# A change to a kernel

A Trainium2 kernel in raw Bass. Each change is traced through the code before it is run; then its result is given, and at the end why.

## The inputs

From the reference program:

~~~python
D_MODEL = 1024
BATCH = 1
SEQ = 2048
DEPTH = 1
DEC_BATCH = 1
DEC_SEQ = 64
PAST_LEN = 128
CHUNK = 64
MIX_WIDTH = D_MODEL
ATTN_WIDTH = MIX_WIDTH // 2
POOL_WIDTH = MIX_WIDTH - ATTN_WIDTH
HEAD_DIM = 64
N_HEADS = ATTN_WIDTH // HEAD_DIM
POOL_WINDOWS = (2, 4, 8, 16)
N_POOL_GROUPS = len(POOL_WINDOWS)
POOL_GROUP = POOL_WIDTH // N_POOL_GROUPS
POOL_HIST = max(POOL_WINDOWS) - 1
Q_BLOCK = 128
EPS = 1e-6
IN_COLS = 4 * ATTN_WIDTH + N_HEADS + 2 * POOL_WIDTH
kernel_name = "fox_pool_hybrid_stream_step"
_drawn_inputs = setup_inputs
def setup_inputs(seed: int = 0) -> dict:
    key = jax.random.key(seed)
    ks = jax.random.split(key, 20)
    f32 = jnp.float32
    D = D_MODEL
    nrm = lambda k, s: jax.random.normal(k, s, f32)
    return {
        "x_prompt": nrm(ks[0], (BATCH, SEQ, D)),
        "x_sample": nrm(ks[1], (DEC_BATCH, DEC_SEQ, D)),
        "c_prompt": nrm(ks[2], (BATCH, D)),
        "c_sample": nrm(ks[3], (DEC_BATCH, D)),
        "cache_k": nrm(ks[4], (DEPTH, DEC_BATCH, PAST_LEN, N_HEADS, HEAD_DIM)),
        "cache_v": nrm(ks[5], (DEPTH, DEC_BATCH, PAST_LEN, N_HEADS, HEAD_DIM)),
        "cache_logf": jax.nn.log_sigmoid(nrm(ks[6], (DEPTH, DEC_BATCH, PAST_LEN, N_HEADS)) + 2.0),
        "state_pool": nrm(ks[7], (DEPTH, DEC_BATCH, POOL_HIST, POOL_WIDTH)),
        "norm_g": 1.0 + 0.05 * nrm(ks[8], (DEPTH, D)),
        "w_ada": 0.3 * D ** -0.5 * nrm(ks[9], (DEPTH, D, 3 * D)),
        "b_ada": 0.02 * nrm(ks[10], (DEPTH, 3 * D)),
        "w_in": D ** -0.5 * nrm(ks[11], (DEPTH, D, IN_COLS)),
        "b_f": 0.1 * nrm(ks[12], (DEPTH, N_HEADS)),
        "w_pool": POOL_GROUP ** -0.5 * nrm(ks[13], (DEPTH, N_POOL_GROUPS, POOL_GROUP, POOL_GROUP)),
        "pool_scale": 1.0 + 0.1 * nrm(ks[14], (DEPTH, POOL_WIDTH)),
        "w_out": MIX_WIDTH ** -0.5 * nrm(ks[15], (DEPTH, MIX_WIDTH, D)),
        "final_g": 1.0 + 0.05 * nrm(ks[16], (D,)),
    }
def setup_inputs(seed=0):
    import zlib
    import numpy as np
    out = dict(_drawn_inputs(seed))
    spreads = {}
    factors = {'cache_k': 8.0, 'cache_v': 8.0, 'cache_logf': 8.0, 'state_pool': 8.0, 'pool_scale': 7.873}
    for name, (base, spread) in spreads.items():
        noise = np.random.default_rng([zlib.crc32(name.encode()), seed]).standard_normal(out[name].shape)
        drawn = base * np.exp(spread * noise) if base else spread * noise
        out[name] = __import__('jax').numpy.asarray(drawn.astype(out[name].dtype))
    for name, factor in factors.items():
        out[name] = (out[name] * factor).astype(out[name].dtype)
    return out
~~~

## The kernel

This version passes the check below. Parts that the changes do not touch are left out, as marked.

~~~python
from contextlib import ExitStack
import concourse.bass as bass
from concourse import mybir
F32 = mybir.dt.float32
F32R = mybir.dt.float32r
BF16 = mybir.dt.bfloat16
ALU = mybir.AluOpType
ACT = mybir.ActivationFunctionType
AX = mybir.AxisListType.X
P = 128
D = 1024
KT = D // P
SEQ = 2048
DEC = 64
# ... lines 15 to 20 left out
HIST = 15
# ... lines 22 to 24 left out
NQ = SEQ // P
EPS = 1e-6
# ... lines 27 to 34 left out
class Scope(ExitStack):
# ... lines 36 to 42 left out
    def sem(self, name):
        return self.enter_context(self.nc.semaphore(f"{self.tag}_{name}"))
def raw(x):
    return x.bitcast(F32)
# ... lines 47 to 55 left out
        self.c0, self.n = CHUNKS[c]
# ... lines 57 to 63 left out
NT = NQ + 1
# ... lines 65 to 69 left out
ACC_RING, M_RING, F_RING, ROW_RING, HL_RING, D_RING = 5, 3, 2, 2, 2, 2
# ... lines 71 to 131 left out
def load_qk(sp, dram, bufs, h, landed, which=range(QK_PARTS)):
# ... lines 133 to 141 left out
    for n in which:
        dst, src = parts[n]
        sp.dma_start(raw(dst), src).then_inc(landed, 16)
def stage_project(nc, io, keep, dram):
# ... lines 146 to 150 left out
    with Scope(nc, "prj") as s:
# ... lines 152 to 170 left out
        with Scope(nc, "val") as a:
# ... lines 172 to 174 left out
            junk = a.sb("junk", [P, D], BF16)
# ... lines 176 to 191 left out
        acc = [s.ps(f"acc{n}", [P, 512]) for n in range(ACC_RING)]
# ... lines 193 to 201 left out
        x_in = [s.sem(f"x_in{n}") for n in range(2)]
# ... lines 203 to 213 left out
        cols, ident = keep["cols"], keep["ident"]
# ... lines 215 to 218 left out
        QUAD = [slice(32 * n, 32 * n + 2) for n in range(4)]
# ... lines 220 to 225 left out
        GATE_SLOT = (GATE_AT + 2) % 2
# ... lines 227 to 305 left out
        def _(sp):
# ... lines 307 to 340 left out
            for kind, x in PROJECT_EVENTS:
# ... lines 342 to 392 left out
                elif kind == "tails":
                    use = ROW_USES["tails", x]
                    m_wait(sp, m_free, ("tails", x), 1)
                    dst = io["pool_prompt"][0, 0] if x == 0 else io["pool_sample"][0, 0]
# ... lines 397 to 431 left out
        def _(pe):
            def turn(t):
# ... lines 434 to 441 left out
                for k in range(KT):
                    mm = pe.transpose(xps[b][:, k * P:k * P + n], xn[t % 2][0:n, k * P:(k + 1) * P], ident[0:n, 0:n])
                mm.then_inc(xturn, 1)
            def gate():
                pe.wait_ge(g_in, 64)
                pe.wait_ge(hf_ok, KT * (GATE_AT + 1))
                for k in range(KT):
                    for n in range(4):
                        cs = slice(n * 256, (n + 1) * 256)
                        mm = pe.matmul(xps[GATE_SLOT][QUAD[n], cs], pair[:, k, :], graw[:, k, cs],
                                       start=(k == 0), stop=(k == KT - 1))
                mm.then_inc(g_full, 1)
            def value(t):
# ... lines 455 to 459 left out
                for h, w, split in ((hhi, vhi_w, w_hi), (hhi, vlo_w, w_lo), (hlo, vhi_w, w_lo)):
                    if h is hlo:
                        pe.wait_ge(lo_ok, t + 1)
                    for k in range(KT):
                        if t == 0:
                            pe.wait_ge(split, k + 1 if h is hhi else KT)
                        for half, (a0, a1) in enumerate(V_HALF):
                            mm = pe.matmul(vps[t % 2][0:n, half, 0:a1 - a0], h[:, k, ts], w[:, k, a0:a1],
# ... lines 468 to 473 left out
            for k in range(KT):
                pe.wait_ge(ada_in[k], 16)
                for n in range(4):
                    mm = pe.matmul(ada[n][QUAD[n], :], pair[:, k, :], slab[:, k, n * 512:(n + 1) * 512],
# ... lines 478 to 482 left out
            for n in range(2 * KT):
                q = n // 4
                mm = pe.transpose(ada[q][:, n % 4 * 2:n % 4 * 2 + 2], mrow[q][:, n % 4 * P:(n % 4 + 1) * P], ident[QUAD[q], QUAD[q]])
# ... lines 486 to 492 left out
            for kind, x in PROJECT_EVENTS:
# ... lines 494 to 497 left out
                if kind == "chunk":
# ... lines 499 to 509 left out
                    for k in range(KT):
                        pe.matmul(out, w[0][:, k, :], hhi[:, k, cs], start=(k == 0), stop=False)
                        pe.matmul(out, w[1][:, k, :], hhi[:, k, cs], start=False, stop=False)
                        mm = pe.matmul(out, w[0][:, k, :], hlo[:, k, cs], start=False, stop=(k == KT - 1))
                    mm.then_inc(full, 1)
                elif kind == "cache":
# ... lines 516 to 518 left out
                    for g in range(PAIRS):
                        mm = pe.transpose(bank[:, g * P:(g + 1) * P], src[:, g * P:(g + 1) * P], ident[:, :])
                    mm.then_inc(m_done, 1)
                elif kind == "state":
                    pe.wait_ge(sp_in, 16)
                    src = of[F_USES["state"].slot]
                    for g in range(GROUPS):
                        mm = pe.transpose(bank[:, 16 * g:16 * g + HIST], src[0:HIST, g * P:(g + 1) * P], ident[0:HIST, 0:HIST])
                    mm.then_inc(m_done, 1)
                elif kind == "f_sum":
                    pe.wait_ge(f_ok, 2)
                    NF = NQ * HEADS
                    for out, l, c in ((bank[:, 0:NF], lf[:, 0:NQ, :].rearrange("p t h -> p h t"), cum[:, 0:NQ, :].rearrange("p t h -> p h t")),
                                      (bank[:, NF:NF + 2 * HEADS], lf[:, NQ:NQ + 2, :], cum[:, NQ:NQ + 2, :])):
                        pe.matmul(out, tri[:, :], l, start=True, stop=False)
                        mm = pe.matmul(out, one[:, :], c, start=False, stop=True)
# ... lines 535 to 539 left out
                elif kind == "k_rows":
                    pe.wait_ge(kf_ok, K_CHUNKS.index(x.i) + 1)
                    src = of[F_USES[x.i].slot]
                    for b, (o, n) in enumerate(k_blocks(x)):
                        mm = pe.transpose(bank[0:n, b * P:(b + 1) * P], src[:, o:o + n], ident[:, :])
# ... lines 545 to 553 left out
                elif kind == "tails":
                    pe.wait_ge(d_ok, NP * GROUPS)
                    for g in range(GROUPS):
                        mm = pe.transpose(bank[0:HIST, g * P:(g + 1) * P], utail[:, x, g, :], ident[:, :])
                    mm.then_inc(m_done, 1)
        @block.scalar
        def _(act):
# ... lines 561 to 649 left out
            for kind, x in PROJECT_EVENTS:
# ... lines 651 to 685 left out
                elif kind == "cache":
# ... lines 687 to 690 left out
                    act.activation(ohi[use.slot][:, :], mps[M_USES["cache", 0].slot][:, :], ACT.Copy).then_inc(z_hi, 1)
                elif kind == "f_turn":
# ... lines 693 to 695 left out
                    act.activation(fhi[:, 0, :], bank[:, 0:P], ACT.Copy).then_inc(f_hi, 1)
                    act.activation(fhi[0:2 * HEADS, 1, :], bank[0:2 * HEADS, P:2 * P], ACT.Copy).then_inc(f_hi, 1)
                elif kind == "z":
# ... lines 699 to 701 left out
                    act.activation(ohi[use.slot][:, 0:w], row[ROW_USES["z", x].slot][:, 0:w], ACT.Copy).then_inc(z_hi, 1)
        @block.vector
        def _(dve):
            def stats(t):
                n = rows_of(t)
                r = [st[0:n, i, t:t + 1] for i in range(6)]
                dve.wait_ge(sq, t + 1)
                dve.tensor_scalar(r[1], r[0], 1.0 / D, EPS, ALU.mult, ALU.add).then_inc(var, 1)
                dve.wait_ge(var, 2 * t + 1)
                dve.reciprocal(r[2], r[1]).then_inc(var, 1)
                dve.wait_ge(rs, t + 1)
                dve.tensor_scalar(r[4], r[3], r[3], r[1], ALU.mult, ALU.mult).then_inc(nr, 1)
                dve.wait_ge(nr, 3 * t + 1)
                dve.tensor_scalar(r[5], r[4], -0.5, 1.5, ALU.mult, ALU.add).then_inc(nr, 1)
                dve.wait_ge(nr, 3 * t + 2)
                dve.tensor_scalar(r[5], r[5], r[3], None, ALU.mult).then_inc(nr, 1)
            def modulate(t):
                n = rows_of(t)
                which = 0 if t < NQ else 1
# ... lines 721 to 724 left out
                for k in range(KT):
                    dve.tensor_scalar(hf[:, t % 2, k * P:k * P + n], src[:, k * P:k * P + n],
                                      keep["scale"][:, k, which:which + 1], keep["shift"][:, k, which:which + 1],
                                      ALU.mult, ALU.add).then_inc(hf_ok, 1)
            def lows(t):
# ... lines 730 to 732 left out
                if t >= 0:
                    last = dve.tensor_tensor(fx[0:n, :, t], vps[t % 2][0:n, 0, HALF:HALF + HEADS], bfb[0:n, :], ALU.add)
                if t == NT - 1:
                    last.then_inc(f_step, 1)
                for d, x, hi in zip(split_slots(t, False), heads(src), split_slots(t, True)):
                    last = dve.tensor_tensor(d[0:n], x, raw(hi[0:n]), ALU.subtract)
                last.then_inc(vlo_ok, 1)
            def pool_part(g, p):
# ... lines 741 to 756 left out
                while n < win_n:
                    dst = bufs[0]
# ... lines 759 to 772 left out
                dve.tensor_tensor(dlo[i % D_RING][:, 0:w], d, raw(dhi[i % D_RING][:, 0:w]), ALU.subtract).then_inc(d_ok, 1)
# ... lines 774 to 777 left out
            dve.tensor_copy(cols[:, :], ada[0][:, 0:NROWS]).then_inc(cols_ok, 1)
            dve.wait_ge(cols_ok, 1)
            dve.tensor_scalar(one_b[:, :], cols[:, ROW_B + KT:ROW_B + 2 * KT], 1.0, None, ALU.add).then_inc(ab, 1)
# ... lines 781 to 788 left out
            for n, (dst, bias) in enumerate(((keep["scale"], one_b[:, :]), (keep["shift"], cols[:, ROW_B:ROW_B + KT]))):
                for q in range(2):
                    ks = slice(4 * q, 4 * q + 4)
                    dve.tensor_tensor(dst[:, ks, :], ada[2 - 2 * n + q][:, 0:KT].rearrange("p (k w) -> p k w", w=2),
                                      bias[:, ks].unsqueeze(2).broadcast_to([P, 4, 2]), ALU.add).then_inc(ab, 1)
            dve.wait_ge(ab, 5)
            dve.tensor_tensor(keep["scale"][:, :, :], keep["scale"][:, :, :],
                              cols[:, ROW_G:ROW_G + KT].unsqueeze(2).broadcast_to(wide), ALU.mult).then_inc(ab, 1)
            dve.wait_ge(ab, 6)
            modulate(0)
            for k in range(KT):
                dve.wait_ge(w_hi, k + 1)
                dve.tensor_tensor(vlo_w[:, k, :], vraw[:, k, :], raw(vhi_w[:, k, :]), ALU.subtract).then_inc(w_lo, 1)
# ... lines 802 to 805 left out
            for t in range(NT):
                if t == GATE_AT:
                    dve.wait_ge(g_full, 1)
                    dve.wait_ge(gb_in, 64)
                    for n in range(4):
                        dve.tensor_tensor(grow[n], xps[GATE_SLOT][QUAD[n], n * 256:(n + 1) * 256], gate_b[n], ALU.add).then_inc(g_ok, 1)
# ... lines 812 to 844 left out
            for kind, x in PROJECT_EVENTS:
                if kind == "chunk" and x.tile.split:
                    use = HL_USES[x.i]
                    dve.wait_ge(split_hi, SPLIT_CHUNKS.index(x.i) + 1)
                    dve.scalar_tensor_tensor(out=olo[use.slot][:, 0:x.n], in0=acc[x.i % ACC_RING][:, 0:x.n],
                                             scalar=SCALE if x.tile.kind == "Q" else 1.0, in1=raw(ohi[use.slot][:, 0:x.n]),
                                             op0=ALU.mult, op1=ALU.subtract).then_inc(free_d, 1)
# ... lines 852 to 863 left out
                elif kind == "f_turn":
                    bank = mps[M_USES["f_turn", 0].slot]
                    dve.wait_ge(f_hi, 2)
                    for n, ps in ((0, slice(0, P)), (1, slice(0, 2 * HEADS))):
                        src, hi = bank[ps, n * P:(n + 1) * P], raw(fhi[ps, n, :])
                        dve.tensor_scalar(fr[ps, 1, n, :], hi, -1.0, None, ALU.mult).then_inc(f_part, 1)
                        dve.tensor_tensor(fr[ps, 0, n, :], src, hi, ALU.subtract).then_inc(f_part, 1)
                        last = dve.scalar_tensor_tensor(out=fr[ps, 2, n, :], in0=src, scalar=-1.0, in1=hi, op0=ALU.mult, op1=ALU.add)
# ... lines 872 to 883 left out
                elif kind == "pool":
                    if x == (0, 0):
# ... lines 886 to 890 left out
                        dve.tensor_tensor(wplo[:, :, :], wp, raw(wphi[:, :, :]), ALU.subtract).then_inc(wp_ok, 1)
                        dve.wait_ge(wp_ok, 2)
                    pool_part(*x)
                elif kind == "z":
# ... lines 895 to 905 left out
                    dve.scalar_tensor_tensor(out=zf, in0=mps[M_USES[key].slot][:, 0:w], scalar=cols[:, ROW_PS + g:ROW_PS + g + 1],
                                             in1=gsc[:, p0:p0 + w], op0=ALU.mult, op1=ALU.mult).then_inc(m_free, 1)
                    dve.wait_ge(z_hi, 2 + g * NP + p)
                    dve.tensor_tensor(olo[hl.slot][:, 0:w], zf, raw(ohi[hl.slot][:, 0:w]), ALU.subtract).then_inc(z_lo, 1)
# ... lines 910 to 930 left out
        self.step, self.c, self.row, self.m, self.part, self.w0, self.n = step, c, row, m, part, w0, n
# ... lines 932 to 939 left out
        self.step, self.q0, self.width, self.cols = step, q0, width, slice(q0, q0 + width)
# ... lines 941 to 955 left out
def plan(st):
# ... lines 957 to 975 left out
    for n, u in enumerate(st.units):
# ... lines 977 to 987 left out
LAST_PIECE = {u.i: max(p.i for p in u.step.pieces if p.c == u.c and (p.row == NQ) == u.dec and p.w0 <= u.w0) for u in UNITS}
ROW_END = {(b.step.index, b.row): b.i for b in BLOCKS if b.last}
NEVER = 1 << 40
class Plan:
    PRIORITY = {"PE": ("turn", "score", "value"), "ACT": ("out", "high", "exp", "w_high"), "DVE": ("low", "add", "score", "den", "w_low")}
    def __init__(self):
# ... lines 994 to 997 left out
        self.tables = {"turn": UNITS, "value": UNITS, "high": UNITS, "low": UNITS, "out": OUTS, "add": OUTS, "exp": PIECES, "den": STEPS,
# ... lines 999 to 1003 left out
    def ready(self, engine, kind, x):
        at = self.at
        if kind == "turn":
            return max(at("exp", LAST_PIECE[x.i]), at("low", x.i - T_RING))
        if kind == "value":
            return max(at("low", x.i), at("add", x.out.i - O_RING) if x.first else 0, self.arrived(x, x.c))
# ... lines 1010 to 1017 left out
        if kind == "out":
            return max(at("value", x.last_unit.i), at("add", x.i - O_RING))
        if kind == "low":
            return at("high", x.i)
        if kind == "add":
# ... lines 1023 to 1028 left out
    def cost(self, engine, kind, x):
# ... lines 1030 to 1042 left out
        return (165 if kind == "score" and x.last else 65) + 207 * (x.width if kind == "add" else x.n) // 200, 130
# ... lines 1044 to 1066 left out
def stage_finish(nc, io, keep, dram):
    KQ = DH + 4
    NB, NU, NO = len(BLOCKS), len(UNITS), len(OUTS)
    with Scope(nc, "att") as s:
        o_raw, o_lo = keep["o_raw"], keep["o_lo"]
        with Scope(nc, "ohi") as a:
            o_hi = a.sb("w", [P, KT, D], F32R)
# ... lines 1074 to 1076 left out
        with Scope(nc, "gat") as a:
            gate = a.sb("gate", [P, 2, D])
            st_ = a.sb("st", [P, 6, NT])
        vt = [s.sb(f"vt{e}", [P, NQ + 2, P], F32R) for e in range(2)]
        SIZES = (4 * 512 + 4 * 1024 + DEC + PAST, 4 * 1536, 4 * SEQ)
        ARENA = SIZES[0] + SIZES[2]
        with Scope(nc, "zin") as a:
            zh = [a.sb(f"zh{n}", [P, KT, P], F32R) for n in range(2)]
            zl = [a.sb(f"zl{n}", [P, KT, P], F32R) for n in range(2)]
            xr = a.sb("xr", [P, 2, D])
            a.sb("gap", [P, ARENA - SIZES[2] - 6 * D])
            y = a.sb("y", [P, 2, D])
            o = a.sb("o", [P, 2, D])
            fg = a.sb("fg", [P, D])
            junk = a.sb("junk", [P, D], BF16)
# ... lines 1092 to 1098 left out
        tmp = s.sb("tmp", [P, 2, 512])
# ... lines 1100 to 1106 left out
        ops = [s.ps(f"ops{n}", [P, 512]) for n in range(O_RING)]
        qk_in = [s.sem(f"qk_in{e}") for e in range(2)]
        v_in = [s.sem(f"v_in{e}") for e in range(2)]
        names = ("s_full", "s_free", "row_ok", "exp_ok", "t_full", "hi_ok", "lo_ok", "val_ok", "low_out", "out_ok",
                 "den_sum", "rec_ok", "g_mul", "g_hi", "g_z", "g_lo")
        (s_full, s_free, row_ok, exp_ok, t_full, hi_ok, lo_ok, val_ok, low_out, out_ok,
         den_sum, rec_ok, g_mul, g_hi, g_z, g_lo) = (s.sem(n) for n in names)
        rd_out, rb_in, z_out = ([s.sem(f"{n}{e}") for e in range(2)] for n in ("rd_out", "rb_in", "z_out"))
# ... lines 1115 to 1128 stand in the diff
        block = s.enter_context(nc.Block())
        def halves(e):
            return (slice(0, DH), slice(DH, P)) if e == 0 else (slice(DH, P), slice(0, DH))
        def weights(st, row, w0, n):
            at = {0: 512 * row, 1: 4 * 512 + (row % 4) * 1024, 2: (row % 4) * 1536, 3: (row % 4) * 2048, 4: 4 * 512 + 4 * 1024}[row // 4]
            at += ARENA - SIZES[st.index % NG] if st.index % 2 else 0
            return wts[0:DEC if row == NQ else P, at + w0:at + w0 + n]
# ... lines 1136 to 1139 left out
        def load_v(sp, h):
            e = h % 2
            v = dram["v"][:, :, bass.ts(h, P)]
            sp.dma_start(raw(vt[e][0:DEC, :, :]), v[:, 0:DEC].rearrange("t p c -> p t c")).then_inc(v_in[e], 16)
            for a, b in ((0, NQ), (NQ + 1, NQ + 2)):
                sp.dma_start(raw(vt[e][DEC:P, a:b, :]), v[a:b, DEC:P].rearrange("t p c -> p t c")).then_inc(v_in[e], 16)
        def load_first_v(eng, c):
            v = dram["v"][:, :, 0:P]
            eng.dma_start(raw(vt[0][:, 4 * c:4 * c + 4, :]), v[4 * c:4 * c + 4].rearrange("t p c -> p t c")).then_inc(v0_in[c], 16)
            if c == 0:
                eng.dma_start(raw(vt[0][0:DEC, NQ, :]), v[NQ, 0:DEC]).then_inc(v0_in[c], 16)
                eng.dma_start(raw(vt[0][:, NQ + 1, :]), v[NQ + 1]).then_inc(v0_in[c], 16)
        def recs(st):
            return 16 * sum(len(x.groups) + (0 in x.groups) - (1 in x.groups) for x in STEPS[:st.index + 1] if x.e == st.e)
        def rec_out(sp, st):
            sp.wait_ge(rec_ok, st.index + 1)
            h, e, r = st.head, st.e, st.rows
            sp.dma_start(dram["rden"][h, P * r.start:P * r.stop].rearrange("(t p) -> p t", p=P),
                         rec[:, e, r], allow_slow_non_contiguous=True).then_inc(rd_out[e], 16)
            if 0 in st.groups:
                sp.dma_start(dram["rden"][h, SEQ:T].rearrange("(p t) -> p t", t=1), rec[0:DEC, e, NQ:NR]).then_inc(rd_out[e], 16)
        def gate_in(sp, st):
            sp.wait_ge(rd_out[0], 16 * NRD * (st.pair + 1))
            sp.wait_ge(rd_out[1], recs(st))
            for out in st.outs:
# ... lines 1165 to 1167 left out
                sp.dma_start(ag[n % 2][:, 0:out.width], dram["ag"][st.pair, :, out.cols]).then_inc(rb_in[n % 2], 16)
                for e in range(2):
                    sp.dma_start(rb[n % 2][halves(e)[0], 0:out.width],
                                 dram["rden"][2 * st.pair + e, out.cols].partition_broadcast(DH)).then_inc(rb_in[n % 2], 16)
                if n >= 1:
                    gate_out(sp, n - 1)
        def gate_out(sp, n):
            out = [x for x in OUTS if x.step.e == 1][n]
            sp.wait_ge(g_lo, n + 1)
            for part, z in enumerate((zhi, zlo)):
                sp.dma_start(dram["z"][part, out.step.pair, :, out.cols], raw(z[n % 2][:, 0:out.width])).then_inc(z_out[n % 2], 16)
# ... lines 1179 to 1193 stand in the diff
            for c in range(4):
                load_first_v(sp, c)
            for n in range(F_RING):
                sp.wait_ge(keep["of_out"][n], 16 * sum(1 for k, v in F_USES.items() if v.slot == n and k not in ("cache", "state")
                                                       and TILE_CHUNKS[k].tile.kind == "AG"))
            load_qk(sp, dram, qk[1], 1, qk_in[1])
            load_v(sp, 1)
            for st in STEPS:
                if st is STEPS[-1]:
                    sp.wait_ge(t_full, STEPS[-2].units[-1].i + 1)
                    load_token(sp, 0)
                    load_token(sp, 1)
                rec_out(sp, st)
                at = st.index % NG
                if at == NG - 1 and st.head + 2 < HEADS:
                    sp.wait_ge(s_full, st.blocks[-1].i + 1)
                    load_qk(sp, dram, qk[st.e], st.head + 2, qk_in[st.e])
                elif at == NG - 1 and st.head + 2 == HEADS:
                    sp.wait_ge(s_full, st.blocks[-1].i + 1)
                    for n in range(2):
                        k = slice(n * KT // 2, (n + 1) * KT // 2)
                        sp.dma_start(o_raw[:, k, :], wv[:, k, :]).then_inc(w_in, 16)
                elif at == 0 and st.head >= 1:
                    sp.wait_ge(val_ok, STEPS[st.index - 1].units[-1].i + 1)
                    if st.head < HEADS - 1:
                        load_v(sp, st.head + 1)
                    else:
                        for which in range(2):
                            sp.dma_start(gate[:, which, :], dram["gate"][which].partition_broadcast(P)).then_inc(p_in, 16)
                if st.e == 1:
# ... lines 1224 to 1235 stand in the diff
                st = x.step
                h, e = st.head, st.e
                if kind == "score":
                    if x is BLOCKS[0]:
                        pe.wait_ge(keep["qk0_in"], QK)
                    elif h >= 1 and x is STEPS[NG * h].blocks[0]:
                        pe.wait_ge(qk_in[e], QK * (h // 2 + e))
# ... lines 1243 to 1245 left out
                    q, k = slice(x.q0, x.q0 + x.m), slice(x.k0, x.k0 + x.n)
                    pe.matmul(bank[0:x.m, 0:x.n], qa[e][:, q], ka[e][:, k], start=True, stop=False)
                    mm = pe.matmul(bank[0:x.m, 0:x.n], qb[e][:, q], kb[e][:, k], start=False, stop=not x.last)
                    if x.last:
                        mm = pe.matmul(bank[0:x.m, x.mask0:x.mask0 + x.m], keep["identb"][0:x.m, 0:x.m],
                                       keep["mask"][0:x.m, 0:x.m], start=False, stop=True)
                    mm.then_inc(s_full, 1)
                elif kind == "turn":
                    need = max(p.i for p in st.pieces if p.c == x.c and (p.row == NQ) == x.dec and p.w0 <= x.w0)
# ... lines 1255 to 1258 left out
                    if x.dec:
                        mm = pe.transpose(bank[0:x.keys, 0:DEC], weights(st, NQ, x.w0, x.keys), keep["ident"][0:DEC, 0:DEC])
                    else:
                        for t in range(x.skip // P, 4):
                            mm = pe.transpose(bank[:, t * P:(t + 1) * P], weights(st, 4 * x.c + t, x.w0, P),
                                              keep["ident"][:, :])
                    mm.then_inc(t_full, 1)
                elif kind == "value":
# ... lines 1267 to 1273 left out
                    pe.wait_ge(lo_ok, x.i + 1)
                    bank = ops[x.out.i % O_RING]
                    b = x.i % W_RING
                    for part in (whi, wlo):
                        mm = pe.matmul(bank[:, x.skip:x.width], vt[e][0:x.keys, x.tile, :],
                                       part[b][0:x.keys, x.skip:x.width],
                                       start=(x.first and part is whi), stop=(x.last and part is wlo))
# ... lines 1281 to 1301 stand in the diff
        def _(act):
            for kind, x in ORDER["ACT"]:
                if kind == "w_high":
                    act.wait_ge(s_full, NB)
                    act.wait_ge(w_in, 32)
                    act.activation(o_hi[:, x.i, :], o_raw[:, x.i, :], ACT.Copy).then_inc(w_hi, 1)
                    continue
                st = x.step
                e = st.e
                if kind == "exp":
# ... lines 1312 to 1316 left out
                    act.activation(w, w, ACT.Exp, bias=nm[0:x.m, e, x.row:x.row + 1],
                                   accum_out=den[0:x.m, e, x.row, x.part:x.part + 1]).then_inc(exp_ok, 1)
                elif kind == "high":
                    act.wait_ge(t_full, x.i + 1)
                    if x.i >= W_RING:
                        act.wait_ge(val_ok, x.i - W_RING + 1)
                    act.activation(whi[x.i % W_RING][0:x.keys, x.skip:x.width], tps[x.i % T_RING][0:x.keys, x.skip:x.width],
                                   ACT.Copy).then_inc(hi_ok, 1)
                elif kind == "out":
                    b = x.i % O_RING
                    main, low = halves(e)
                    act.wait_ge(val_ok, x.last_unit.i + 1)
# ... lines 1329 to 1347 stand in the diff
                if kind == "w_low":
                    dve.wait_ge(w_hi, x.i + 1)
                    dve.tensor_tensor(o_lo[:, x.i, :], o_raw[:, x.i, :], raw(o_hi[:, x.i, :]), ALU.subtract).then_inc(w_lo, 1)
                    continue
                st = x.step if kind != "den" else x
                e = st.e
                if kind == "score":
# ... lines 1355 to 1357 left out
                    dve.tensor_scalar(weights(st, x.row, x.w0, x.n), sps[x.i % S_RING][0:x.m, 0:x.n],
                                      1.0, None, ALU.mult, ALU.max,
                                      accum_out=top[0:x.m, e, x.row, x.b:x.b + 1]).then_inc(s_free, 1)
# ... lines 1361 to 1364 left out
                elif kind == "low":
                    b = x.i % W_RING
                    dve.wait_ge(hi_ok, x.i + 1)
                    dve.tensor_tensor(wlo[b][0:x.keys, x.skip:x.width], tps[x.i % T_RING][0:x.keys, x.skip:x.width],
                                      raw(whi[b][0:x.keys, x.skip:x.width]), ALU.subtract).then_inc(lo_ok, 1)
                elif kind == "add":
# ... lines 1371 to 1375 left out
                    dve.tensor_tensor(att[main, x.cols], ops[b][main, 0:x.width], tmp[main, b, 0:x.width],
                                      ALU.add).then_inc(out_ok, 1)
                elif kind == "den":
                    r = x.rows
                    dve.wait_ge(exp_ok, x.pieces[-1].i + 1)
                    if x.index % NG == 0 and x.head >= 2:
                        dve.wait_ge(rd_out[e], 16 * NRD * (x.head // 2))
                    if x.index % NG >= 1:
                        dve.tensor_tensor(den[:, e, r, 0], den[:, e, r, 0], den[:, e, r, 1], ALU.add).then_inc(den_sum, 1)
                        dve.wait_ge(den_sum, 2 * x.head + x.index % NG)
                    else:
# ... lines 1387 to 1422 stand in the diff
                if out.step.e == 0:
                    continue
                pair, cols = out.step.pair, out.cols
                n = gates(out)
                hi, lo = zhi[n % 2][:, 0:out.width], zlo[n % 2][:, 0:out.width]
                a, r = ag[n % 2][:, 0:out.width], rb[n % 2][:, 0:out.width]
                pool.wait_ge(rb_in[n % 2], 48 * (n // 2 + 1))
                pool.tensor_tensor(a, a, r, ALU.mult).then_inc(g_mul, 1)
# ... lines 1431 to 1434 left out
                pool.tensor_tensor(hi, a, att[:, cols], ALU.mult).then_inc(g_hi, 1)
                pool.tensor_tensor(r, a, att[:, cols], ALU.mult).then_inc(g_z, 1)
                pool.wait_ge(g_hi, n + 1)
                pool.wait_ge(g_z, n + 1)
                pool.tensor_tensor(lo, r, raw(hi), ALU.subtract).then_inc(g_lo, 1)
_IN = ["x_prompt", "x_sample", "c_prompt", "c_sample", "cache_k", "cache_v", "cache_logf", "state_pool",
       "norm_g", "w_ada", "b_ada", "w_in", "b_f", "w_pool", "pool_scale", "w_out", "final_g"]
_OUT = [("y_prompt", (1, SEQ, D)), ("y_sample", (1, DEC, D)),
        ("k_prompt", (1, 1, SEQ, HEADS, DH)), ("v_prompt", (1, 1, SEQ, HEADS, DH)), ("logf_prompt", (1, 1, SEQ, HEADS)),
        ("pool_prompt", (1, 1, HIST, A)),
        ("k_sample", (1, 1, DEC, HEADS, DH)), ("v_sample", (1, 1, DEC, HEADS, DH)), ("logf_sample", (1, 1, DEC, HEADS)),
        ("pool_sample", (1, 1, HIST, A))]
_SCRATCH = {"v": [NQ + 2, P, HEADS * P], "k": [PAIRS, 2, P, TC], "q": [PAIRS, 2, P, T], "ag": [PAIRS, P, T],
            "fqp": [4, HEADS, SEQ], "fqd": [4, HEADS, DEC], "fkp": [4, HEADS, SEQ], "fkd": [4, HEADS, DEC + PAST],
            "gate": [2, D], "z": [2, KT, P, T], "rden": [HEADS, T]}
def build(nc, io):
    dram = {n: nc.dram_tensor(f"scratch_{n}", s, F32, kind="Internal").ap() for n, s in _SCRATCH.items()}
    with Scope(nc, "keep") as s:
        keep = {
            "ident": s.sb("ident", [P, P]), "identb": s.sb("identb", [P, P], BF16), "mask": s.sb("mask", [P, P], BF16),
            "cols": s.sb("cols", [P, NROWS]),
            "shift": s.sb("shift", [P, KT, 2]), "scale": s.sb("scale", [P, KT, 2]),
# ... lines 1457 to 1460 left out
        with Scope(nc, "til") as b:
# ... lines 1462 to 1464 left out
            with Scope(nc, "fgt") as f:
                keep["lx"] = f.sb("lx", [P, 5, NT * HEADS])
                keep["cum"] = f.sb("cum", [P, NT + 1, HEADS])
                keep["fs"] = f.sb("fs", [P, NQ * HEADS + 2 * HEADS])
# ... lines 1469 to 1478 left out
        with Scope(nc, "raw") as a:
            keep["o_raw"] = a.sb("w", [P, KT, D])
        with Scope(nc, "olo") as a:
            keep["o_lo"] = a.sb("w", [P, KT, D], F32R)
# ... lines 1483 to 1485 left out
        with Scope(nc, "xn0") as a:
            keep["xn0"] = a.sb("xn0", [P, D])
        keep["of"] = [s.sb(f"of{n}", [P, 512]) for n in range(F_RING)]
        keep["qk0_in"] = s.sem("qk0_in")
        keep["of_out"] = [s.sem(f"of_out{n}") for n in range(F_RING)]
        stage_project(nc, io, keep, dram)
        stage_finish(nc, io, keep, dram)
def kernel(**inputs):
# ... lines 1494 to 1497 left out
    arrays, io = {}, {}
    for name in _IN:
        a = np.ascontiguousarray(inputs[name])
        arrays[f"in_{name}"] = a
        io[name] = nc.dram_tensor(f"in_{name}", a.shape, mybir.dt.from_np(a.dtype), kind="ExternalInput").ap()
    for name, shape in _OUT:
        io[name] = nc.dram_tensor(f"out_{name}", shape, F32, kind="ExternalOutput").ap()
    build(nc, io)
    r = run_bass_kernel_spmd(nc, [arrays], core_ids=[0])
    return tuple(r.results[0][f"out_{name}"] for name, _ in _OUT)
~~~

## The check

Each version is built for the chip and then run in the instruction-level simulator with its race detector on. The run must end, and the outputs must be finite and agree with the reference within bounds. A version can fail by a data race, a semaphore race, a deadlock, NaN or inf, wrong values, a read of memory that it has not written, or a refusal by the build. The simulator fills memory that was never written with NaN and refuses most reads of bytes that still belong to an earlier tile.

## Change 1, to the kernel above

~~~diff
--- before.py
+++ after.py
@@ -1115,14 +1115,18 @@
         QK, V = 16 * 10, 16 * 3
         NS, NRD = 5, NG + 1
         v0_in = [s.sem(f"v0_in{c}") for c in range(4)]
-        names = ("w_in", "w_hi", "w_lo", "p_in", "fg_in", "full0", "full1", "yg", "yr", "sq", "var", "rs", "nr", "o_ok")
-        w_in, w_hi, w_lo, p_in, fg_in, full0, full1, yg, yr, sq, var, rs, nr, o_ok = (s.sem(f"f_{n}") for n in names)
+        names = ("w_in", "w_hi", "w_lo", "p_in", "fg_in", "full0", "full1", "yg", "yr", "sq", "var", "rs", "nr", "o_ok",
+                 "d_low", "yd", "var0", "o_half", "o_half2", "y_last")
+        w_in, w_hi, w_lo, p_in, fg_in, full0, full1, yg, yr, sq, var, rs, nr, o_ok, \
+            d_low, yd, var0, o_half, o_half2, y_last = (s.sem(f"f_{n}") for n in names)
         z_in = [s.sem(f"z_in{n}") for n in range(2)]
         x_in = [s.sem(f"x_in{n}") for n in range(2)]
         y_out = [s.sem(f"y_out{n}") for n in range(2)]
         full_h = (full0, full1)
         acc = [[sps[0], sps[1]], [tps[0], tps[1]]]
         W = [P] * NQ + [DEC]
+        TOKENS = [0, 1, NQ] + list(range(2, NQ))
+        LAST_TILE = len(TOKENS) - 1
         wv = io["w_out"][0].rearrange("(k p) n -> p k n", p=P)
         LAST = NS * (PAIRS - 1)
         FIRST_UNITS = [next(u.i for u in UNITS if u.c == c) for c in range(4)]
@@ -1179,15 +1183,17 @@
         def z_gate(t):
             order = [out.q0 for out in OUTS if out.step.pair == PAIRS - 1 and out.step.e == 1]
             return LAST + order.index(SEQ if t == NQ else 512 * (t // 4))
-        def load_token(sp, t):
-            b, n, c0, g = t % 2, W[t], t * P, z_gate(t)
-            if t >= 2:
-                sp.wait_ge(full1, t - 1)
+        def load_token(sp, i):
+            t = TOKENS[i]
+            b, n, c0, g = i % 2, W[t], t * P, z_gate(t)
+            if i >= 2:
+                sp.wait_ge(full1, i - 1)
             sp.wait_ge(z_out[g % 2], 32 * (g // 2 + 1))
-            for part, (z, z_pair) in enumerate(((zh, 0), (zl, 1))):
-                sp.dma_start(raw(z[b][:, :, 0:n]), dram["z"][z_pair, :, :, c0:c0 + n].rearrange("k p c -> p k c")).then_inc(z_in[b], 16)
-            if t >= 2:
-                sp.wait_ge(yr, 2 * (t - 1))
+            low = zl[b][:, :, 0:n] if t < NQ else zh[b][:, :, DEC:2 * DEC]
+            for part, z in enumerate((zh[b][:, :, 0:n], low)):
+                sp.dma_start(raw(z), dram["z"][part, :, :, c0:c0 + n].rearrange("k p c -> p k c")).then_inc(z_in[b], 16)
+            if i >= 2:
+                sp.wait_ge(yr, 2 * (i - 1))
             sp.dma_start(xr[0:n, b, :], io["x_prompt"][0, c0:c0 + n, :] if t < NQ else io["x_sample"][0]).then_inc(x_in[b], 16)
         @block.sync
         def _(sp):
@@ -1224,12 +1230,16 @@
                     gate_in(sp, st)
             sp.wait_ge(t_full, NU)
             sp.dma_start(fg[:, :], io["final_g"].partition_broadcast(P)).then_inc(fg_in, 16)
-            for t in range(2, len(W)):
-                load_token(sp, t)
-                if t == 3:
+            for i in range(2, len(TOKENS)):
+                load_token(sp, i)
+                if i == 3:
                     gate_out(sp, NS * PAIRS - 1)
             for n in range(2):
                 sp.wait_ge(z_out[n], 32 * (NS * PAIRS // 2))
+            t, n = TOKENS[-1], W[TOKENS[-1]]
+            sp.wait_ge(o_half, 1)
+            sp.dma_start(io["y_prompt"][0, t * P:t * P + n, 0:512], o[0:n, LAST_TILE % 2, 0:512]).then_inc(y_last, 16)
+            sp.wait_ge(y_last, 16)
         @block.tensor
         def _(pe):
             for kind, x in ORDER["PE"]:
@@ -1281,21 +1291,25 @@
                     mm.then_inc(val_ok, 1)
             pe.wait_ge(s_free, NB)
             pe.wait_ge(lo_ok, NU)
-            for t, n in enumerate(W):
-                b = t % 2
-                pe.wait_ge(z_in[b], 32 * (t // 2 + 1))
-                if t >= 2:
-                    pe.wait_ge(yg, 2 * (t - 1))
-                turns = [(k, (0, 1)) for k in range(KT)] if t < len(W) - 1 else [(k, (m,)) for m in range(2) for k in range(KT)]
+            for i, t in enumerate(TOKENS):
+                b, n = i % 2, W[t]
+                pe.wait_ge(z_in[b], 32 * (i // 2 + 1))
+                if i >= 2:
+                    pe.wait_ge(yg, 2 * (i - 1))
+                turns = [(k, (0, 1)) for k in range(KT)] if i < LAST_TILE else [(k, (m,)) for m in range(2) for k in range(KT)]
                 for k, halves_ in turns:
-                    if t == 0:
+                    if i == 0:
                         pe.wait_ge(w_lo, k + 1)
                     for m in halves_:
                         cols = slice(m * 512, (m + 1) * 512)
-                        out = acc[b][m][0:n, :]
-                        pe.matmul(out, zh[b][:, k, 0:n], o_hi[:, k, cols], start=(k == 0), stop=False)
-                        pe.matmul(out, zh[b][:, k, 0:n], o_lo[:, k, cols], start=False, stop=False)
-                        mm = pe.matmul(out, zl[b][:, k, 0:n], o_hi[:, k, cols], start=False, stop=(k == KT - 1))
+                        if t < NQ:
+                            out = acc[b][m][0:n, :]
+                            pe.matmul(out, zh[b][:, k, 0:n], o_hi[:, k, cols], start=(k == 0), stop=False)
+                            pe.matmul(out, zh[b][:, k, 0:n], o_lo[:, k, cols], start=False, stop=False)
+                            mm = pe.matmul(out, zl[b][:, k, 0:n], o_hi[:, k, cols], start=False, stop=(k == KT - 1))
+                        else:
+                            pe.matmul(acc[b][m][:, :], zh[b][:, k, :], o_hi[:, k, cols], start=(k == 0), stop=False)
+                            mm = pe.matmul(acc[b][m][:, :], zh[b][:, k, :], o_lo[:, k, cols], start=False, stop=(k == KT - 1))
                         if k == KT - 1:
                             mm.then_inc(full_h[m], 1)
         @block.scalar
@@ -1329,19 +1343,38 @@
                     if x.i >= O_RING:
                         act.wait_ge(out_ok, x.i - O_RING + 1)
                     act.activation(tmp[main, b, 0:x.width], ops[b][low, 0:x.width], ACT.Copy).then_inc(low_out, 1)
-            for t, n in enumerate(W):
-                b = t % 2
-                act.wait_ge(yr, 2 * (t + 1))
-                if t >= 1:
-                    act.wait_ge(sq, t)
-                act.activation(junk[0:n, :], y[0:n, b, :], ACT.Square, accum_out=st_[0:n, 0, t:t + 1]).then_inc(sq, 1)
-                act.wait_ge(var, 2 * t + 2)
-                act.activation(st_[0:n, 3, t:t + 1], st_[0:n, 2, t:t + 1], ACT.Sqrt).then_inc(rs, 1)
-                act.wait_ge(o_ok, t + 1)
-                dst = io["y_prompt"][0, t * P:t * P + n, :] if t < NQ else io["y_sample"][0]
-                act.dma_start(dst, o[0:n, b, :]).then_inc(y_out[b], 16)
+            for i, t in enumerate(TOKENS):
+                b, n = i % 2, W[t]
+                if t == NQ:
+                    for m in range(2):
+                        act.wait_ge(full_h[m], i + 1)
+                        act.activation(tmp[0:n, m, :], acc[b][m][DEC:2 * DEC, :], ACT.Copy).then_inc(d_low, 1)
+                if i < LAST_TILE:
+                    act.wait_ge(yr, 2 * (i + 1))
+                    if i >= 1:
+                        act.wait_ge(sq, i)
+                    act.activation(junk[0:n, :], y[0:n, b, :], ACT.Square, accum_out=st_[0:n, 0, i:i + 1]).then_inc(sq, 1)
+                else:
+                    for m in range(2):
+                        act.wait_ge(yr, 2 * i + m + 1)
+                        act.wait_ge(sq, i + m)
+                        act.activation(junk[0:n, 0:512], y[0:n, b, m * 512:(m + 1) * 512], ACT.Square,
+                                       accum_out=st_[0:n, 5 * m, i:i + 1]).then_inc(sq, 1)
+                act.wait_ge(var, 2 * i + 2)
+                act.activation(st_[0:n, 3, i:i + 1], st_[0:n, 2, i:i + 1], ACT.Sqrt).then_inc(rs, 1)
+                if i < LAST_TILE:
+                    act.wait_ge(o_ok, i + 1)
+                    dst = io["y_prompt"][0, t * P:t * P + n, :] if t < NQ else io["y_sample"][0]
+                    act.dma_start(dst, o[0:n, b, :]).then_inc(y_out[b], 16)
+                else:
+                    act.wait_ge(nr, 3 * i + 3)
+                    act.wait_ge(o_ok, i + 2)
+                    act.activation(o[0:n, b, 512:D], o[0:n, b, 512:D], ACT.Copy, scale=st_[0:n, 4, i:i + 1]).then_inc(o_half2, 1)
+                    act.wait_ge(o_half2, 1)
+                    act.dma_start(io["y_prompt"][0, t * P:t * P + n, 512:D], o[0:n, b, 512:D]).then_inc(y_last, 16)
             for n in range(2):
-                act.wait_ge(y_out[n], 16 * len(W[n::2]))
+                act.wait_ge(y_out[n], 16 * len(TOKENS[n:LAST_TILE:2]))
+            act.wait_ge(y_last, 32)
         @block.vector
         def _(dve):
             for kind, x in ORDER["DVE"]:
@@ -1387,36 +1420,62 @@
                         dve.reciprocal(rec[0:DEC, e, NQ:NR], den[0:DEC, e, NQ:NR, 0])
                     dve.reciprocal(rec[:, e, r], den[:, e, r, 0]).then_inc(rec_ok, 1)
             dve.wait_ge(p_in, 32)
-            for t, n in enumerate(W):
-                b = t % 2
+            for i, t in enumerate(TOKENS):
+                b, n = i % 2, W[t]
                 which = 0 if t < NQ else 1
+                r = [st_[0:n, j, i:i + 1] for j in range(6)]
+                def residual(m):
+                    cols = slice(m * 512, (m + 1) * 512)
+                    dve.wait_ge(x_in[b], 16 * (i // 2 + 1))
+                    dve.wait_ge(yg, 2 * i + m + 1)
+                    if t == NQ:
+                        dve.wait_ge(yd, m + 1)
+                    dve.tensor_tensor(y[0:n, b, cols], y[0:n, b, cols], xr[0:n, b, cols], ALU.add).then_inc(yr, 1)
                 for m in range(2):
                     cols = slice(m * 512, (m + 1) * 512)
-                    dve.wait_ge(full_h[m], t + 1)
-                    dve.tensor_tensor(y[0:n, b, cols], acc[b][m][0:n, :], gate[0:n, which, cols], ALU.mult).then_inc(yg, 1)
-                dve.wait_ge(x_in[b], 16 * (t // 2 + 1))
-                for m in range(2):
-                    cols = slice(m * 512, (m + 1) * 512)
-                    dve.wait_ge(yg, 2 * t + m + 1)
-                    dve.tensor_tensor(y[0:n, b, cols], y[0:n, b, cols], xr[0:n, b, cols], ALU.add).then_inc(yr, 1)
-                r = [st_[0:n, i, t:t + 1] for i in range(6)]
-                dve.wait_ge(sq, t + 1)
-                dve.tensor_scalar(r[1], r[0], 1.0 / D, EPS, ALU.mult, ALU.add).then_inc(var, 1)
-                dve.wait_ge(var, 2 * t + 1)
+                    dve.wait_ge(full_h[m], i + 1)
+                    if t < NQ:
+                        dve.tensor_tensor(y[0:n, b, cols], acc[b][m][0:n, :], gate[0:n, which, cols], ALU.mult).then_inc(yg, 1)
+                    else:
+                        dve.wait_ge(d_low, m + 1)
+                        dve.tensor_tensor(y[0:n, b, cols], acc[b][m][0:n, :], tmp[0:n, m, :], ALU.add).then_inc(yg, 1)
+                        dve.wait_ge(yg, 2 * i + m + 1)
+                        dve.tensor_tensor(y[0:n, b, cols], y[0:n, b, cols], gate[0:n, which, cols], ALU.mult).then_inc(yd, 1)
+                    if i == LAST_TILE:
+                        residual(m)
+                        dve.wait_ge(yr, 2 * i + m + 1)
+                        if m == 0:
+                            dve.wait_ge(y_out[b], 16 * (i // 2))
+                        dve.tensor_tensor(o[0:n, b, cols], y[0:n, b, cols], fg[0:n, cols], ALU.mult).then_inc(o_ok, 1)
+                        dve.wait_ge(sq, i + m + 1)
+                        if m == 0:
+                            dve.tensor_scalar(r[0], r[0], 1.0 / D, EPS, ALU.mult, ALU.add).then_inc(var0, 1)
+                            dve.wait_ge(var0, 1)
+                        else:
+                            dve.tensor_scalar(r[1], r[5], 1.0 / D, r[0], ALU.mult, ALU.add).then_inc(var, 1)
+                if i < LAST_TILE:
+                    residual(0)
+                    residual(1)
+                    dve.wait_ge(sq, i + 1)
+                    dve.tensor_scalar(r[1], r[0], 1.0 / D, EPS, ALU.mult, ALU.add).then_inc(var, 1)
+                dve.wait_ge(var, 2 * i + 1)
                 dve.reciprocal(r[2], r[1]).then_inc(var, 1)
-                dve.wait_ge(rs, t + 1)
+                dve.wait_ge(rs, i + 1)
                 dve.tensor_scalar(r[4], r[3], r[3], r[1], ALU.mult, ALU.mult).then_inc(nr, 1)
-                dve.wait_ge(nr, 3 * t + 1)
+                dve.wait_ge(nr, 3 * i + 1)
                 dve.tensor_scalar(r[5], r[4], -0.5, 1.5, ALU.mult, ALU.add).then_inc(nr, 1)
-                dve.wait_ge(nr, 3 * t + 2)
+                dve.wait_ge(nr, 3 * i + 2)
                 dve.tensor_scalar(r[4], r[5], r[3], None, ALU.mult).then_inc(nr, 1)
-                dve.wait_ge(nr, 3 * t + 3)
-                if t == 0:
+                dve.wait_ge(nr, 3 * i + 3)
+                if i == 0:
                     dve.wait_ge(fg_in, 16)
-                if t >= 2:
-                    dve.wait_ge(y_out[b], 16 * (t // 2))
-                dve.scalar_tensor_tensor(out=o[0:n, b, :], in0=y[0:n, b, :], scalar=r[4], in1=fg[0:n, :],
-                                         op0=ALU.mult, op1=ALU.mult).then_inc(o_ok, 1)
+                if i < LAST_TILE:
+                    if i >= 2:
+                        dve.wait_ge(y_out[b], 16 * (i // 2))
+                    dve.scalar_tensor_tensor(out=o[0:n, b, :], in0=y[0:n, b, :], scalar=r[4], in1=fg[0:n, :],
+                                             op0=ALU.mult, op1=ALU.mult).then_inc(o_ok, 1)
+                else:
+                    dve.tensor_scalar(o[0:n, b, 0:512], o[0:n, b, 0:512], r[4], None, ALU.mult).then_inc(o_half, 1)
         @block.gpsimd
         def _(pool):
             for out in OUTS:
~~~

### Trace

1. The hunks in order.
- Semaphores `d_low, yd, var0, o_half, o_half2, y_last` are added, with `TOKENS = [0, 1, 16, 2, ..., 15]` and `LAST_TILE = 16`.
- `load_token` is indexed by position i. The decode tile's low part goes to `zh[b][:, :, 64:128]`.
- The sync queue runs the new order and stores the first half of the last tile itself, on `y_last`.
- PE runs the new order. The decode tile uses 128 stationary columns and two matmuls per k.
- ACT copies PSUM rows 64:128 into `tmp`, does two half squares on the last tile, and scales and stores the second half of `o` on `y_last`.
- DVE gets `residual(m)`, the decode add through `tmp`, and a split path for the last tile.

2. Decode arithmetic. `zh[0]` holds hi in columns 0:64 and lo in 64:128, so all 128 columns are written before the full-width read. The two DMAs raise `z_in[0]` by 32, and PE at i=2 waits for 64. Rows 0:64 collect hi·o_hi + hi·o_lo, and rows 64:128 collect lo·o_hi + lo·o_lo. Their sum is the wanted product plus one small extra term. Each bank has `start` at k=0 and `stop` at k=7. The values agree.

3. Can the early load of tile 16 deadlock? At i=2 sync waits on `z_out` for the gate of the output with q0=SEQ, while `gate_out(sp, 19)` is issued only after i=3. If the decode output were gate 19, sync would block on itself. `SIZES[0]` contains `DEC + PAST`, and `SIZES[st.index % NG]` places the decode rows in a head's first step. The last step has size `4 * SEQ`, which is group 3. `gate_in` issues `gate_out(n - 1)` each time, so gates through 18 are out before the load loop. Decode lies among the earlier gates, so its load does not depend on gate 19.

4. Ring waits by position. At i=2, `full1 >= 1` frees `zh[0]` after tile 0, and `yr >= 2` frees `xr[0]`. At i=9, `full1 >= 8` and `yr >= 16` match the finish of position 7. At i=16, `full1 >= 15` and `yr >= 30` match position 14. Every position before the last gives two `yr` and one `full1`; the decode tile's extra multiply uses `yd` and leaves `yg` at two per tile.

5. Decode PSUM traffic. ACT waits `full_h[m] >= 3`, reads `acc[0][m]` rows 64:128 and raises `d_low`. DVE waits `d_low >= m + 1` before it reads rows 0:64 of that bank. While ACT reads the bank for m=1, DVE reads the one for m=0. PE at i=3 uses `acc[1]`; at i=4 it waits `yg >= 6`, which follows both ACT reads. The Trainium skill's PSUM page makes a bank and quadrant shared by two engines the hazard, and these waits separate them.

6. `tmp` was read by the earlier "add" work. DVE issues all of that before its first `yg`. PE needs `yg >= 2` before tile i=2, and ACT needs that tile's `full0`. Does a later DVE increment cover an earlier DVE instruction? The kernel already uses this: the decode reciprocal into `rec` has no increment, and sync reads it after `rec_ok` from the following reciprocal. The chain reaches ACT's write of `tmp`.

7. Decode update of `y`: the sum raises `yg` to 5 and 6. DVE waits those before the in-place gate multiply, and `residual` waits `yd >= m + 1` before adding. The read-after-write pairs are each waited.

8. Last tile, i=16, t=15, b=0. `x_in[0] >= 144` matches nine loads. `yg` goes 33, 34 and `yr` 33, 34. ACT's half squares wait `yr` 33 then 34 and raise `sq` to 17 then 18; DVE waits 17 then 18. `y_out[0] >= 128` matches eight stores at positions 0 to 14. `o_ok` ends at 18, and ACT waits 18.

9. The statistics: r0 becomes sum/D + EPS, waited through `var0`. Then `r[1] = r[5]/D + r[0]` raises `var` to 33 and the reciprocal to 34, and ACT waits 34. r5 is overwritten only after its read has finished, by `var >= 33`. r4 is complete at `nr >= 51`. Both halves of the row enter the mean. An immediate beside a per-partition scalar, and a Copy with a `[P, 1]` scale, fit what the skill says of the two engines' operands.

10. The in-place scale of `o[..., 0:512]` has no wait on `o_ok` 17. Is it a race on DVE? Between them DVE waits `nr >= 51`, raised by a later DVE instruction; by the usage in step 6 that covers the older write. ACT's half is columns 512:1024, disjoint, and waits both `nr` and `o_ok`.

11. Final stores. Sync: `wait_ge(o_half, 1)`, a DMA with `then_inc(y_last, 16)`, then `sp.wait_ge(y_last, 16)`. ACT: `wait_ge(o_half2, 1)`, a DMA with `then_inc(y_last, 16)`, then `act.wait_ge(y_last, 32)`. Two DMAs from two queues increment one semaphore. Is either ordered after the sync wait? ACT's DMA depends on `nr`, `o_ok` and `o_half2`, none of which sync raises. Sync's DMA depends on `o_half` from DVE. The two are concurrent.

12. Consequence: `y_last` can reach 16 from ACT's store alone, or from a mix of both, while sync's own store is still in flight. The skill's DMA page warns of exactly this: with two DMAs in flight on one semaphore, a wait for the first sixteen can be filled by the other's completions. The 32 wait on ACT needs both and is sound. The 16 wait on sync is ambiguous on the printed lines. It guards no later read, so no value changes, but ACT's increment is not ordered with it.

13. End counts: `y_out[n] >= 16 * 8` on ACT is right for both n. No wait lacks an increment.

14. Weighing: data order, counts, banks and values close. The remaining fault is `sp.wait_ge(y_last, 16)`, which different increments can meet on any schedule where the two stores overlap. The forecast is a semaphore race report at the kernel's tail; the doubt is whether a wait with nothing behind it is reported.

Verdict before the run: it fails with a semaphore race (chance of passing: 24 in 100).

### Result

The version failed with a semaphore race.

~~~text
SemaphoreRace: SP (I-15861) waits for semaphore $229 att_f_y_last >= 16, which can be met by SP (I-6915) (incremented it to 16) and also by Activation (I-13407) (incremented it to 32): on hardware the wait may pass after either.
~~~

## Trying a fix

Steps 11 and 12 found it: `att_f_y_last` is `y_last`, the SP wait is for 16, and the SP and Activation increments to 16 and 32 are the two final stores. Each store needs its own count; `y_out[b]` already serves Activation's output stores.

~~~diff
--- before.py
+++ after.py
@@ -1372,8 +1372,7 @@
                     act.activation(o[0:n, b, 512:D], o[0:n, b, 512:D], ACT.Copy, scale=st_[0:n, 4, i:i + 1]).then_inc(o_half2, 1)
                     act.wait_ge(o_half2, 1)
-                    act.dma_start(io["y_prompt"][0, t * P:t * P + n, 512:D], o[0:n, b, 512:D]).then_inc(y_last, 16)
+                    act.dma_start(io["y_prompt"][0, t * P:t * P + n, 512:D], o[0:n, b, 512:D]).then_inc(y_out[b], 16)
             for n in range(2):
-                act.wait_ge(y_out[n], 16 * len(TOKENS[n:LAST_TILE:2]))
-            act.wait_ge(y_last, 32)
+                act.wait_ge(y_out[n], 16 * len(TOKENS[n::2]))
         @block.vector
         def _(dve):
~~~

Only the SP store now raises `y_last`, so 16 has one meaning. Activation's last store takes `y_out[0]` from 128 to 144, and its final waits become 144 and 128. DVE's earlier wait for 128 stays sound, because that store follows `o_ok` 18, which DVE raises after the wait. Both stores are still awaited and no semaphore is added. The remaining risk is a second fault, hidden by the first, in the split last tile or the decode path. Chance of passing: 88 in 100.

The patched version passed the check.

The run confirms that separate counts end the reported race; the patched version was not run on a chip. It cures the fault and adds no order between the stores. The scalar queue gives up its joint wait, and the split stays. "Each store needs its own count" is too strong: the wait for 32 was sound on the shared count. The store's new count and the new closing waits belong together: with the store moved alone, `act.wait_ge(y_last, 32)` could never be met. A sync wait for 32 on the shared count would also have needed both stores; it was not tried.

## Why change 1 failed

When DMAs share one completion semaphore, a wait on it names its event only if it needs all the unordered increments, or if the others are ordered after the wait or after the increments that it counts. Neither order holds between the two stores. The Trainium skill's DMA page gives the hazard: completions of one DMA in flight can fill the count awaited for the other.

Before the change the scalar queue alone issued the stores to `y_prompt` and `y_sample`, on `y_out[b]`, and its closing waits asked for every increment.

On a chip (not run) the early pass would be harmless by the printed code: the wait is the last line of the sync block, guards no read or reuse, and the wait for 32 covers both stores. Only the checker objects.

The trace in hindsight. Steps 11 and 12 decided it, and they hold. Recounted and agreeing for the failing version: `x_in[0]` 144 for nine loads, `yr` 33 and 34, `sq` 17 and 18, `var` 34, `nr` 51, `o_ok` 18, and eight stores on each `y_out`. In the patched version `y_out[0]` takes a ninth, so its closing wait is 144, while `y_out[1]` stays at 128.

The doubt in step 14, whether a wait with nothing behind it is reported, is settled: it is. Steps 6 and 10 rested on the kernel's existing usage, that a later vector increment covers an earlier vector instruction. The patched version keeps those lines and passes, so the simulator accepts them; that says nothing about the chip. The trace named no second fault.

To carry over. When DMAs share one completion semaphore, as in a final store split over two queues, compare each wait with the total of the increments that are ordered neither after the wait nor after those it is meant to count: a wait below that total can be met by another DMA, and the check reports it even where the wait guards nothing.
